# A change to a kernel

A Trainium2 kernel in raw Bass. Each change is traced through the code before it is run; then its result is given, and at the end why.

## The inputs

From the reference program:

~~~python
D_MODEL = 1024
BATCH = 1
SEQ = 256
DEPTH = 2
DEC_BATCH = 8
DEC_SEQ = 8
PAST_LEN = 1024
PAGE_SIZE = 128
D_MIX = D_MODEL
D_A = D_MIX // 2
H_A = 4
DV_A = D_A // H_A
DQK_A = DV_A // 2
D_B = D_MIX - D_A
H_B = 4
DK_B = D_B // H_B
DV_B = D_B // H_B
CONV_W = 4
CHUNK = 64
Q_BLOCK = 128
D_FF = 2816
N_EXPERTS = 8
TOP_K = 2
D_FF_E = 2816
ALPHA = (2 * DEPTH) ** 0.25
BETA_INIT = (8 * DEPTH) ** -0.25
LN_EPS = 1e-5
N_DENSE = (DEPTH + 1) // 2
N_MOE = DEPTH // 2
A_Q = 2 * H_A * DQK_A
A_K = 2 * H_A * DQK_A
A_V = H_A * DV_A
B_QKV = 3 * D_B
B_BETA = H_B
B_DECAY = H_B
B_GATE = D_B
D_IN = A_Q + A_K + A_V + B_QKV + B_BETA + B_DECAY + B_GATE
SPLIT_IDX = (A_Q, A_Q + A_K, A_Q + A_K + A_V, A_Q + A_K + A_V + B_QKV,
             A_Q + A_K + A_V + B_QKV + B_BETA, A_Q + A_K + A_V + B_QKV + B_BETA + B_DECAY)
kernel_name = 'hymba_diffattn_gdn_deepnorm_adaln_step'
~~~

The reference program's inputs, by name, type and shape:

~~~text
x_prompt: float32 [1, 256, 1024]
x_sample: float32 [8, 8, 1024]
cache_k: float32 [2, 80, 128, 4, 128]
cache_v: float32 [2, 80, 128, 4, 128]
state_conv: float32 [2, 8, 3, 1536]
state_delta: float32 [2, 8, 4, 128, 128]
page_table: int32 [8, 8]
c_prompt: float32 [1, 1024]
c_sample: float32 [8, 1024]
w_in: float32 [2, 1024, 3592]
w_out: float32 [2, 1024, 1024]
lam_params: float32 [2, 4, 64]
subln_a: float32 [2, 128]
conv_w: float32 [2, 4, 1536]
a_log: float32 [2, 4]
dt_bias: float32 [2, 4]
norm_b: float32 [2, 128]
ada_w: float32 [2, 1024, 6144]
ada_b: float32 [2, 6144]
ln1_g: float32 [2, 1024]
ln1_b: float32 [2, 1024]
ln2_g: float32 [2, 1024]
ln2_b: float32 [2, 1024]
dense_w_up: float32 [1, 1024, 5632]
dense_w_down: float32 [1, 2816, 1024]
moe_router: float32 [1, 1024, 8]
moe_router_b: float32 [1, 8]
moe_w_up: float32 [1, 8, 1024, 5632]
moe_w_down: float32 [1, 8, 2816, 1024]
~~~

## The kernel

This version passes the check below. Parts that the changes do not touch are left out, as marked.

~~~python
from contextlib import ExitStack
import math
import numpy as np
import concourse.bass as bass
from concourse import mybir
ALU = mybir.AluOpType
ACT = mybir.ActivationFunctionType
AX = mybir.AxisListType
F32 = mybir.dt.float32
I32 = mybir.dt.int32
P = 128
D = 1024
# ... lines 13 to 17 left out
NTOK = SEQ + NS
DEPTH = 2
# ... lines 20 to 31 left out
ALPHA = (2 * DEPTH) ** 0.25
LN_EPS = 1e-5
NEG = -1e30
LAM_INIT = [0.8 - 0.6 * math.exp(-0.3 * l) for l in range(DEPTH)]
# ... lines 36 to 58 left out
C_LOW = C_SEQM + 8
C_ROW = C_LOW + 64
C_IOTA = C_ROW + 3
# ... lines 62 to 67 left out
NC = C_ADD + 9
# ... lines 69 to 110 left out
def constant_tables():
# ... lines 112 to 125 left out
    c[:, C_ROW] = [SLOPE[h] for h in rh]
    c[:, C_ROW + 1] = rm == 0
    c[:, C_ROW + 2] = rm == 1
# ... lines 129 to 149 left out
ARENA = 3 * 512 + 4 * P + 2 * SEQ + PAST + NPAIR * NS + DEPTH * 256 + 12 * 27 + 3 * 512
class Chain:
# ... lines 152 to 159 left out
    def done(self, per, times):
        assert self.n - self.start == per, (self.n - self.start, per)
        self.extra, self.n = 0, self.start + per * times
def trunk_kernel(nc, x_p, x_s, cache_k, cache_v, st_conv, st_delta, ptab, c_p, c_s, w_in, w_out, lam_p,
# ... lines 164 to 166 left out
    with ExitStack() as ctx:
# ... lines 168 to 185 left out
        mod = sb("mod", [P, DEPTH, 48, 9])
        arena = sb("arena", [P, ARENA])
        at = [0]
        def piece(n):
            at[0] += n
            assert at[0] <= ARENA, at[0]
# ... lines 192 to 197 left out
        lamb = piece(DEPTH * 256).rearrange("p (l n) -> p l n", l=DEPTH)
        tail = piece(12 * 27).rearrange("p (f n) -> p f n", f=12)
        kst = piece(3 * 512).rearrange("p (a n) -> p a n", a=3)
        vecT = sb("vecT", [P, 3, P])
        siluC = sb("siluC", [P, KT, 32])
        C = sb("C", [P, NC])
# ... lines 204 to 207 left out
        lnv = sb("lnv", [P, NTOK])
        wba = sb("wba", [P, DEPTH * KT + 3, 8])
# ... lines 210 to 214 left out
        lamw = sb("lamw", [P, DEPTH, 8])
        lamc = sb("lamc", [P, DEPTH, 2])
        adt = sb("adt", [P, 2, DEPTH, H])
        brb = sb("brb", [P, NE])
        pt_sb = sb("pt_sb", [1, NSEQ * NPG], I32)
        rowb = mixT[:, :, :].rearrange("p k t -> p (k t)")[0:27, 0:3 * 512]
        ctmp = sb("ctmp", [P, 2, NTOK])
# ... lines 222 to 224 left out
        def cut(n):
            off[0] += n
            assert off[0] <= REGION, off[0]
# ... lines 228 to 249 left out
        LT2, LM2 = tail.rearrange("p f n -> p (f n)")[:, 0:256], lnv[:, 0:256]
# ... lines 251 to 255 left out
        LM1 = ctmp[:, :, :].rearrange("p a t -> p (a t)")[:, 0:512]
# ... lines 257 to 262 left out
        bbs1 = lamb.rearrange("p l n -> p (l n)")
# ... lines 264 to 268 left out
        PREP = [(Gb0, bbs0, QK0, XT0, None, kd0, PP0, LT0, LM0, X0, PP0), (Gb1, bbs1, QK1, XT1, qd1, kd1, PP1, LT1, LM1, X1, PP1),
# ... lines 270 to 289 left out
        ident = C[:, C_ID:C_ID + P]
        tri = C[:, C_TRI:C_TRI + P]
        def c3(t, a):
            return t[:, :, 0:a] if len(t.shape) == 3 else t.rearrange("p (h t) -> p h t", h=H)[:, :, 0:a]
        s_tab = sem("tables_loaded")
# ... lines 295 to 300 left out
        s_vec = sem("vectors_copied")
# ... lines 302 to 321 left out
        s_hist = sem("history_loaded")
# ... lines 323 to 327 left out
        s_conv = sem("conv_done")
        s_csil = sem("conv_silu")
# ... lines 330 to 333 left out
        s_lam = sem("lambda_ready")
# ... lines 335 to 398 left out
        s_tab2 = sem("late_tables_loaded")
# ... lines 400 to 423 left out
        s_cd = sem("dve_chain")
# ... lines 425 to 454 left out
                    code(leaves[k])
                with eng.Else():
                    chain(k + 1)
            chain(0)
        def wsrc(w, col):
            return w[:, bass.ds(col, CH)].rearrange("(k p) n -> p k n", p=P)
        N_TAB = [0, 0]
        def first_ada(sp, k):
# ... lines 463 to 488 stand in the diff
                sp.dma_start(dst, src).then_inc(s_tab2, 16)
            ld_late(C[:, P:], t_c[:, P:])
            for l in range(DEPTH):
                ld_late(lamb[:, l, :], lam_p[l:l + 1].rearrange("o a b -> o (a b)").to_broadcast([P, 256]))
            ld_late(dP[:], t_dp.rearrange("p (a n) -> p a n", a=2))
            ld_late(dS[:], t_ds)
            ld_late(dN[:], t_dn.rearrange("p (a n) -> p a n", a=NPAIR))
            for l in range(DEPTH):
                ld_late(wba[:, l * KT:(l + 1) * KT, :], w_in[l][:, 3072:3080].rearrange("(k p) n -> p k n", p=P))
                ld_late(adt[:, 0, l, :], a_log[l:l + 1, :].to_broadcast([P, H]))
                ld_late(adt[:, 1, l, :], dt_bias[l:l + 1, :].to_broadcast([P, H]))
            ld_late(wr[:, 0:KT, :], m_r[0].rearrange("(k p) n -> p k n", p=P))
            ld_late(brb[:], m_rb[0:1, :].to_broadcast([P, NE]))
# ... lines 502 to 509 stand in the diff
                sp.dma_start(dst, src).then_inc(full(pos)[0], 16)
            def load_ada(l, q, k):
                pos = ada_pos(l, q, k)
                load(ring[:, pos % RING, :], ada_src(l, q, k), pos)
            for k in range(2, RING):
                first_ada(sp, k)
            for k in range(RING, KT):
                load_ada(0, 0, k)
# ... lines 518 to 528 left out
                    sp.wait_ge(s_chunk, p - RING + 1 + e * MLP_POS)
                    sp.sem_inc(full(p)[0], 16)
            for l in range(DEPTH):
                if l > 0:
                    sp.wait_ge(s_chunk, POS_MLP[l - 1])
                    sp.dma_start(rowb[0:24, :], st_conv[l].rearrange("s r n -> (s r) n")).then_inc(s_hist, 16)
                for c in range(N_WIN):
                    load(chunk(win_pos(l, c)), wsrc(w_in[l], WIN_COLS[c]), win_pos(l, c))
                    if 1 <= c <= KT:
# ... lines 538 to 544 stand in the diff
                    load_ada(l, 2, k)
                def out_weights():
                    for c in range(4):
                        load(chunk(POS_WO[l] + c), wsrc(w_out[l], CH * c), POS_WO[l] + c)
                if l == 0:
                    sp.wait_ge(s_pt, 16)
                else:
                    sp.wait_ge(s_mB, 3 * l)
# ... lines 553 to 567 left out
                if l == 0:
# ... lines 569 to 571 left out
                    sp.dma_start(dP[:], t_dp.rearrange("p (a n) -> p a n", a=2)).then_inc(s_tab2, 16)
                    mlp(dw_up[0], dw_dn[0], POS_MLP[0])
                else:
                    sp.wait_ge(s_route, 1)
                    for i, ranks in enumerate(STAGES):
# ... lines 577 to 579 left out
                        def slot(p, nk, W, src):
                            sp.wait_ge(s_chunk, POS_MLP[1] + ST_POS[i] + p - RING + 1)
                            sp.dma_start(moe_slot(i, p, nk, W), src.rearrange("(k p) n -> p k n", p=P)).then_inc(moe_full(i, p)[0], 16)
# ... lines 583 to 618 left out
        def _(pool):
# ... lines 620 to 627 left out
            nc.gpsimd.memset(wba[:, DEPTH * KT:, :], 0.0).then_inc(s_ones, 1)
            nc.gpsimd.memset(wr[:, KT:, :], 0.0).then_inc(s_ones, 1)
            pool.wait_ge(s_pt, 16)
            def store(dst, src):
                pool.dma_start(dst, src).then_inc(s_out, 16)
            for l in range(DEPTH):
# ... lines 634 to 656 left out
                store(cv_p[l, 0], rowb[0:3, :])
                store(cv_s[l].rearrange("s r n -> (s r) n"), rowb[3:27, :])
# ... lines 659 to 671 left out
            pool.wait_ge(s_out, 16 * 8 * DEPTH)
# ... lines 673 to 679 left out
        def _(pe):
# ... lines 681 to 687 left out
            def ln(n, k0=0, between=None):
                ln_mean(n, range(k0, KT))
                if between:
                    between()
                for k in range(4):
                    if k % 2 == 0:
                        pe.wait_ge(s_sq, 4 * n + k // 2 + 1)
                    mm(ps[:, 1, 0:NTOK], mean1[:], sq[:, k, :], start=(k == 0), stop=False)
                for p in (2, 3):
                    pe.wait_ge(s_sa, 2 * n + p - 1)
                    m = mm(ps[:, 1, 0:NTOK], mean1[:], sq[:, 2 * p, :], start=False, stop=(p == 3))
                m.then_inc(s_mean, 1)
# ... lines 700 to 702 left out
            def fill(n, b):
                for _ in range(n):
                    mm(ps[:, b, 0:P], onesm[:], mean1[:], start=True, stop=True)
# ... lines 706 to 719 left out
            def narrow_rows(n, b):
                pe.wait_ge(s_narc, n + 1)
                for t, (c0, nt) in enumerate(TILES):
                    m = mm(ps[0:nt, b, 8 * t:8 * t + 8], lnv[:, c0:c0 + nt], C[:, C_GRP:C_GRP + 8], start=True, stop=True)
# ... lines 724 to 832 left out
            def turn_columns(bank, src, G, c):
                if G == 4 and c == 2:
                    tr(ps[:, bank, 0:P], src[:, 0:P], ident)
                    return tr(ps[:, bank, P:P + 64], src[0:64, P:2 * P], ident[0:64, 0:64])
                for j in range(GROUPS[c][1] // (G * P)):
                    m = tr(ps[:, bank, j * P:(j + 1) * P], src[:, j * P:(j + 1) * P], ident)
# ... lines 839 to 869 left out
            def down_small(segs, d, i):
                e, d = d // 12, d % 12
                M = segs[1 + e][1]
# ... lines 873 to 944 left out
            def two_experts(segs, i):
                n_act, n_dve = 2 * i, 3 * i
                pack(segs, i)
                for x in range(2):
# ... lines 949 to 991 left out
                    for d0 in range(0, 12, 2):
# ... lines 993 to 1010 left out
                        for d, f0, nf in rows:
                            w = take_moe(i, SIDE * x + 24 + d, nf, D)
                            for f in range(f0, f0 + nf):
                                for r0, nr, b in ([(0, P, 4)] if n == P else TALL[x]):
                                    src = ffS if n == P else ff
                                    for h in range(2):
                                        m = mm(ps[0:nr, b + h, :], src[:, f, r0:r0 + nr], w[:, f - f0, 512 * h:512 * (h + 1)],
                                               start=(f == 0), stop=(f == FT - 1))
                            m.then_inc(s_chunk, 1)
                fill(10, 7)
# ... lines 1021 to 1051 left out
            def vectors():
                pe.wait_ge(s_tab, N_TABLES)
                for b, n in enumerate((100, 96, 64, 72)):
                    m = tr(ps[:, 5, b * P:b * P + n], vrow[0:n, b, :], ident[0:n, 0:n])
                m.then_inc(s_vecT, 1)
            def history(l):
                pe.wait_ge(s_hist, 16 * (l + 1))
                for f in range(12):
                    m = tr(ps[:, 7, 24 * f:24 * f + 24], rowb[0:24, f * P:(f + 1) * P], ident[0:24, 0:24])
                m.then_inc(s_histT, 1)
            def first_rows(ks):
# ... lines 1063 to 1082 stand in the diff
            for l in range(DEPTH):
                if l > 0:
                    ln(4 * l)
                    history(l)
                    fill(10, 3)
                for c in range(N_WIN):
                    w = take(win_pos(l, c))
                    if c >= 3:
# ... lines 1091 to 1098 left out
                if l == 0:
                    pe.wait_ge(s_tab2, N_LATE)
# ... lines 1101 to 1110 left out
                def l2_sums(b):
# ... lines 1112 to 1116 left out
                    for o in range(2):
                        m = mm(ps[:, 6 + o, 0:NTOK], onesm[:], ctmp[:, o, :], start=True, stop=True)
# ... lines 1119 to 1151 left out
                        pe.wait_ge(s_pM, 8 * l + u - 1)
                    for m_ in range(2):
                        r = slice(64 * m_, 64 * m_ + 64)
                        m = mm(ps[:, 2 * (u % 2) + m_, 0:nk], pA[r, h, qt * P:(qt + 1) * P],
                               pA[r, 4 + h, 0:nk], start=True, stop=True)
                    m.then_inc(s_pS, 1)
                scores(0)
                for u, (h, qt) in enumerate(units):
# ... lines 1160 to 1171 stand in the diff
                    for kb in range(qt + 1):
                        m = mm(ps[:, 5, 0:P], va[:, kb, h * P:(h + 1) * P], ptr[:, u % 2, kb * P:(kb + 1) * P],
                               start=(kb == 0), stop=(kb == qt))
                    m.then_inc(s_pV, 1)
                ada_turn(l, 2, 7)
                pe.wait_ge(s_pO, 8 * (l + 1))
                def turn_key(i, n):
                    g = NPAIR * l + i
# ... lines 1180 to 1238 left out
                def turn_out(i):
                    g = NPAIR * l + i
                    for a in range(2):
                        pe.wait_ge(s_ob, 2 * g + a + 1)
                        m = mm(ps[:, 6, 32 * a:32 * (a + 1)], ob[:, a, :], C[:, C_PAIR + 32 * a:C_PAIR + 32 * (a + 1)],
                               start=True, stop=True)
                    m.then_inc(s_oT, 1)
                def tile_sets():
# ... lines 1247 to 1270 left out
                    def turned(k, src):
                        begin(k)
                        for h in range(H):
                            m = tr(unit(h), src[:, h, :], ident)
# ... lines 1275 to 1295 left out
                    X, XT, LM, PP = [[c3(PREP[T][i], P) for T in range(2)] for i in (9, 3, 8, 10)]
# ... lines 1297 to 1300 left out
                    for v in range(1, 7):
                        k = 6 + 6 * v
                        for T in range(2):
                            pe.wait_ge(s_lm, 17 * l + 2 * v + T + 1)
                            product(k + T, LM[T], X[T])
# ... lines 1306 to 1333 left out
                    triT, same = C[0:NS, C_TRIS:C_TRIS + NS], C[0:NS, C_SAME:C_SAME + NS]
# ... lines 1335 to 1444 left out
                def attention_sum(g):
# ... lines 1446 to 1448 left out
                    mm(ps[:, 6 - g % 2, 0:NTOK], onesm[:], ctmp[:, g % 2, :], start=True, stop=True).then_inc(s_os, 1)
# ... lines 1450 to 1459 left out
                fill(4, 3)
                attention_sum(0)
                pe.wait_ge(s_kqc, 2 * (l + 1))
                for h in range(H):
                    for b in range(2):
                        m = mm(ps[:, 0, h * P + 64 * b:h * P + 64 * b + 64], Rsb[:, 512 * b + h * P:512 * b + (h + 1) * P],
                               C[:, C_KQ:C_KQ + 64], start=True, stop=True)
# ... lines 1467 to 1469 left out
                fill(4, 3)
# ... lines 1471 to 1475 left out
                fill(4, 3)
# ... lines 1477 to 1481 left out
                fill(4, 3)
# ... lines 1483 to 1491 left out
                fill(4, 1)
# ... lines 1493 to 1508 left out
                ln(4 * l + 1, 6, lambda: next_rows((0,)))
                next_rows((1, 2, 3))
                if l:
                    fill(10, 3)
                ln(4 * l + 2, 0, lambda: next_rows((4,)))
                next_rows((5, 6, 7))
                if l:
                    fill(10, 3)
                if l == 0:
                    dense()
                else:
                    narrow(wr, 7, 2 * l + 1)
                    narrow_rows(DEPTH, 6).then_inc(s_rt, 1)
# ... lines 1522 to 1538 left out
                    fill(20, 6)
# ... lines 1540 to 1543 left out
                ln(4 * l + 3, 6 if l == 0 else 0)
                if l + 1 < DEPTH:
                    fill(10, 3)
# ... lines 1547 to 1553 left out
        def _(act):
# ... lines 1555 to 1558 left out
            def ln_stats(n):
# ... lines 1560 to 1563 left out
                link(A(lnv[:], ps[:, 1, 0:NTOK], ACT.Ln, bias=cols[:, 0:1]))
                A(rstd[:, 0, :], lnv[:], ACT.Exp, scale=-0.5).then_inc(s_rstd, 1)
# ... lines 1566 to 1573 left out
            def ln_post(n, l, half):
                ln_stats(n)
                for k in range(KT):
                    act.wait_ge(s_xn, 4 * n + k // 2 + 1)
                    c = 32 * half + 8 * l + k
                    A(xT[:, k, :], xc[:, k, :], ACT.Identity, scale=vecT[:, 2, c:c + 1],
                      bias=vecT[:, 2, c + 16:c + 17]).then_inc(s_lnin, 1)
            def rinv(out, psum, scale, bias, last):
# ... lines 1582 to 1587 stand in the diff
            link(A(siluC[:, :, 0:1], cps[:, 0:8].rearrange("p (k o) -> p k o", o=1), ACT.Silu))
            A(siluC[:, :, 1:9], cps[:, 8:72].rearrange("p (s k) -> p k s", k=8), ACT.Silu).then_inc(s_vec, 1)
            A(vecT[:, 0, 0:100], ps[:, 5, 0:100], ACT.Copy).then_inc(s_vec, 1)
            A(vecT[:, 1, 0:96], ps[:, 5, P:P + 96], ACT.Copy).then_inc(s_vec, 1)
            A(vecT[:, 2, 0:64], ps[:, 5, 2 * P:2 * P + 64], ACT.Copy).then_inc(s_vec, 1)
            ln_exp_table()
            def mod_rows(l, q, bank):
                act.wait_ge(s_chunk, ada_pos(l, q, KT - 1) + 1)
                if l or q:
                    act.wait_ge(s_adT, 3 * l + q)
                A(mrow, ps[:, bank, :], ACT.Copy).then_inc(s_adE, 1)
            ln_stats(0)
            for l in range(DEPTH):
                act.wait_ge(s_vec, 4)
# ... lines 1602 to 1611 stand in the diff
                    act.wait_ge(s_conv, 12 * l + f + 1)
                    A(pB[:, f, 0:NTOK], ctmp[:, f % 2, :], ACT.Silu).then_inc(s_csil, 1)
                for c in range(N_WIN):
                    act.wait_ge(s_chunk, win_pos(l, c) + 1)
                    b = 2 * (c % 3)
                    if c < 4:
                        A(pA[:, 2 * c:2 * c + 2, :], ps[:, b:b + 2, 0:NTOK], ACT.Copy,
                          scale=DQK ** -0.5 if c < 2 else 1.0).then_inc(s_pev, 1)
# ... lines 1620 to 1636 left out
                for b in range(5):
                    if b < 4:
                        if b >= 1:
                            act.wait_ge(s_l2s, 4 * l + b)
                        A(ctmp[:], pB[:, 2 * b:2 * b + 2, 0:NTOK], ACT.Square).then_inc(s_l2q, 1)
                    if b >= 1:
                        g = b - 1
                        act.wait_ge(s_l2s, 4 * l + g + 1)
                        if g >= 1:
# ... lines 1646 to 1651 stand in the diff
                link(A(small[:, 60:64], adt[:, 0, l, :], ACT.Exp))
                A(small[:, 36:48].rearrange("p (t e) -> p t e", e=4), small[:, 0:24].rearrange("p (t e) -> p t e", e=8)[:, :, 0:4], ACT.Exp, scale=-1.0).then_inc(s_bta, 1)
                for u in range(8):
                    h, qt = u // 2, u % 2
                    nk = P * (qt + 1)
                    act.wait_ge(s_pM, 8 * l + u + 1)
                    for m_ in range(2):
                        m = A(scb[:, u % 2, 512 * m_:512 * m_ + nk], scb[:, u % 2, 512 * m_:512 * m_ + nk], ACT.Exp,
# ... lines 1660 to 1689 left out
                def pair_exp(i):
                    act.wait_ge(s_sM, NPAIR * l + i + 1)
                    A(scb[:, 0, :], scb[:, 0, :], ACT.Exp, bias=small[:, 108:109], accum_out=small[:, 110:111]).then_inc(s_sE, 1)
# ... lines 1693 to 1707 left out
                def tile_sets():
                    def gate_exp(k, T):
                        act.wait_ge(s_uw, N_SETS * l + k + 1)
                        act.wait_ge(s_gGc, 3 * l + T + 1)
                        A(c3(PREP[T][0], P), c3(ps[:, 7, :], P), ACT.Exp).then_inc(s_unit, 1)
                    def copied(k, dst):
                        act.wait_ge(s_uw, N_SETS * l + k + 1)
                        A(dst, ps[:, 7, :], ACT.Copy).then_inc(s_unit, 1)
                    def decays(T):
                        b = T_SUMS[T]
                        A(PREP[T][6], PREP[T][6], ACT.Exp)
                        A(small[:, b + 8:b + 12], small[:, b + 8:b + 12], ACT.Exp).then_inc(s_gE, 1)
# ... lines 1720 to 1729 left out
                    def out_rstd(k, T):
# ... lines 1731 to 1733 left out
                        A(sGs[T], sGs[T], ACT.Exp, scale=-0.5).then_inc(s_gor, 1)
# ... lines 1735 to 1758 left out
                    A(Gb2, ps[:, 7, 0:256].rearrange("p (h t) -> p h t", h=H), ACT.Exp).then_inc(s_unit, 1)
                    A(QK2[0:NS], QK2[0:NS], ACT.Exp)
                    A(small[0:NS, b + 8:b + 12], small[0:NS, b + 8:b + 12], ACT.Exp).then_inc(s_gE, 1)
# ... lines 1762 to 1837 left out
                def square_out(h):
                    if h >= 2:
                        act.wait_ge(s_os, H * l + h - 1)
                    A(ctmp[:, h % 2, :], oA[:, h, :], ACT.Square).then_inc(s_oq, 1)
# ... lines 1842 to 1868 left out
                A(sG2[:, 0:256], sG2[:, 0:256], ACT.Exp, scale=-0.5).then_inc(s_gor, 1)
# ... lines 1870 to 1894 left out
                def silu_columns(dst, bank, G, c):
                    if G == 4 and c == 2:
                        A(dst[:, 0:P], ps[:, bank, 0:P], ACT.Silu)
                        return A(dst[0:64, P:2 * P], ps[0:64, bank, P:2 * P], ACT.Silu)
                    n = GROUPS[c][1] // G
                    return A(dst[:, 0:n], ps[:, bank, 0:n], ACT.Silu)
                def turned_columns(dst, bank, M, G, c):
                    if G == 4 and c == 2:
                        A(dst[:, 16:20, :], ps[:, bank, 0:P].rearrange("p (g t) -> p g t", g=4), ACT.Copy)
                        return A(dst[:, 20:22, :], ps[:, bank, P:P + 64].rearrange("p (g t) -> p g t", g=2), ACT.Copy)
                    J = GROUPS[c][1] // (G * P)
                    return A(dst[:, 8 * c:8 * c + G * J, :].rearrange("p (g j) t -> p j g t", g=G),
                             ps[:, bank, 0:J * P].rearrange("p (j g t) -> p j g t", j=J, g=G), ACT.Copy)
                def silu_small(segs, g, i):
                    M = segs[1 + g // 3][1]
# ... lines 1910 to 1919 left out
                def turn_small(segs, g, i):
                    M = segs[1 + g // 3][1]
# ... lines 1922 to 1997 left out
                else:
                    act.wait_ge(s_out, 16 * 8 * DEPTH)
# ... lines 2000 to 2003 left out
                    A(small[:, 72:96], small[:, 72:96], ACT.Exp).then_inc(s_rte, 1)
# ... lines 2005 to 2013 left out
        def _(dve):
            V = nc.vector
            link = Chain(dve, s_cd)
            def ln(n, between=None):
                dve.wait_ge(s_mean, 2 * n + 1)
                for p in range(4):
                    V.tensor_tensor(xc[:, 2 * p:2 * p + 2, :], xT[:, 2 * p:2 * p + 2, :],
                                    ps[:, 0:1, 0:NTOK].to_broadcast([P, 2, NTOK]), ALU.subtract).then_inc(s_xc, 1)
                for p in (2, 3):
                    dve.wait_ge(s_sq, 4 * n + p + 1)
                    V.tensor_tensor(sq[:, 2 * p, :], sq[:, 2 * p, :], sq[:, 2 * p + 1, :], ALU.add).then_inc(s_sa, 1)
                dve.wait_ge(s_rstd, n + 1)
                for p in range(4):
                    V.tensor_tensor(xc[:, 2 * p:2 * p + 2, :], xc[:, 2 * p:2 * p + 2, :],
                                    rstd[:, 0:1, :].to_broadcast([P, 2, NTOK]), ALU.mult).then_inc(s_xn, 1)
                    if between:
                        between(p)
# ... lines 2031 to 2035 left out
            def ln_mod(n, l, half):
                def samples(p):
# ... lines 2038 to 2040 left out
                    V.tensor_tensor(t, t, per_seq(l, 24 * half + 2 * p, 2), ALU.add).then_inc(s_hs, 1)
                dve.wait_ge(*mods(l, half))
                if n > 0:
                    ln(n, samples)
# ... lines 2045 to 2048 left out
            def residual(src, k0, l, half, last=True):
# ... lines 2050 to 2052 left out
                for o in range(2):
                    V.scalar_tensor_tensor(out=xT[:, k0 + o, 0:SEQ], in0=src[:, o, 0:SEQ], scalar=mod[:, l, g0 + o, 0:1],
                                           in1=xT[:, k0 + o, 0:SEQ], op0=ALU.mult, op1=ALU.add)
                t = seqs(ctmp[:, :, 0:NS])
                if last:
                    dve.wait_ge(s_lnin, KT * (4 * l + 2 * half + 1) + k0)
                link(V.tensor_tensor(t, seqs(src[:, :, SEQ:NTOK]), per_seq(l, g0, 2), ALU.mult))
                m = V.tensor_tensor(xT[:, k0:k0 + 2, SEQ:], xT[:, k0:k0 + 2, SEQ:], ctmp[:, :, 0:NS], ALU.add)
# ... lines 2061 to 2067 left out
            dve.wait_ge(s_vec, 4)
            def mod_add(l, q, bank):
                dve.wait_ge(s_adT, 3 * l + q + 1)
                for h in range(2):
                    f = 16 * q + 8 * h
                    V.scalar_tensor_tensor(out=mod[:, l, f:f + 8, :], in0=ps[:, bank, 72 * h:72 * h + 72].rearrange("p (f j) -> p f j", j=9),
                                           scalar=1.0 if (q, h) in ((0, 1), (2, 0)) else 0.0,
                                           in1=vecT[:, 0, 48 * l + f:48 * l + f + 8].rearrange("p (f o) -> p f o", o=1).to_broadcast([P, 8, 9]),
                                           op0=ALU.add, op1=ALU.add).then_inc(s_modev, 1)
            ln(0)
            for l in range(DEPTH):
# ... lines 2079 to 2102 stand in the diff
                    dve.wait_ge(s_pev, N_WIN * l + 5 + f // 2)
                    if f >= 2:
                        dve.wait_ge(s_csil, 12 * l + f - 1)
                    smp = pB[:, f, 3 + SEQ:3 + SEQ + 88].rearrange("p (s r) -> p s r", r=11)
                    out_s = ctmp[:, f % 2, SEQ:].rearrange("p (s r) -> p s r", r=DSEQ)
                    out_p = ctmp[:, f % 2, 0:SEQ]
                    wc = lambda i: vecT[:, 1, 48 * l + 12 * i + f:48 * l + 12 * i + f + 1]
                    V.tensor_scalar(out_p, pB[:, f, 0:SEQ], wc(0), None, ALU.mult)
                    link(V.tensor_scalar(out_s, smp[:, :, 0:DSEQ], wc(0), None, ALU.mult))
                    for i in range(1, CW):
                        m = V.scalar_tensor_tensor(out=out_p, in0=pB[:, f, i:i + SEQ], scalar=wc(i), in1=out_p, op0=ALU.mult, op1=ALU.add)
                        m = V.scalar_tensor_tensor(out=out_s, in0=smp[:, :, i:i + DSEQ], scalar=wc(i), in1=out_s, op0=ALU.mult, op1=ALU.add)
# ... lines 2115 to 2120 stand in the diff
                dve.wait_ge(s_ba, l + 1)
                link(V.tensor_copy(small[:, 0:16], ps[:, 7, 0:16]))
                V.tensor_copy(small[0:NS, 16:24], ps[0:NS, 7, 16:24]).then_inc(s_bae, 1)
                dve.wait_ge(s_bae, l + 1)
                ba = small[:, 0:24].rearrange("p (t e) -> p t e", e=8)
                u = small[:, 24:36].rearrange("p (t e) -> p t e", e=4)
                t3 = lambda a: small[:, a:a + 12].rearrange("p (t e) -> p t e", e=4)
                bc3 = lambda t: t.rearrange("p (o e) -> p o e", o=1).to_broadcast([P, 3, H])
                link(V.tensor_tensor(u, ba[:, :, 4:8], bc3(adt[:, 1, l, :]), ALU.add))
# ... lines 2130 to 2155 left out
                V.tensor_copy(rowb[0:27, :].rearrange("p (a n) -> p a n", a=3), ps[0:27, 3:6, :]).then_inc(s_tailc, 1)
                dve.wait_ge(s_bta, l + 1)
                link(V.tensor_scalar(small[:, 36:48], small[:, 36:48], 1.0, None, ALU.add))
                link(V.reciprocal(small[:, 36:48], small[:, 36:48]))
                link(V.scalar_tensor_tensor(out=small[:, 24:36], in0=small[:, 24:36], scalar=0.0, in1=small[:, 48:60],
                                            op0=ALU.max, op1=ALU.add))
                link(V.tensor_tensor(u, u, bc3(small[:, 60:64]), ALU.mult))
                V.tensor_scalar(small[:, 24:36], small[:, 24:36], -1.0, None, ALU.mult).then_inc(s_bt, 1)
                def p_max(uu):
# ... lines 2165 to 2169 left out
                    for m_ in range(2):
                        m = V.scalar_tensor_tensor(out=scb[:, uu % 2, 512 * m_:512 * m_ + nk], in0=dP[:, qt, 0:nk], scalar=SLOPE[h],
                                                   in1=ps[:, 2 * (uu % 2) + m_, 0:nk], op0=ALU.mult, op1=ALU.add)
                    link(m)
                    V.tensor_reduce(small[:, 100 + 4 * (uu % 2):102 + 4 * (uu % 2)],
                                    scb[:, uu % 2, 0:1024].rearrange("p (a n) -> p a n", a=2)[:, :, 0:nk],
                                    AX.X, ALU.max, negate=True).then_inc(s_pM, 1)
                def p_probs(uu):
                    nk = P * (uu % 2 + 1)
                    b = 102 + 4 * (uu % 2)
                    dve.wait_ge(s_pE, 8 * l + uu + 1)
                    link(V.reciprocal(small[:, b:b + 2], small[:, b:b + 2]))
                    link(V.tensor_scalar(small[:, b + 1:b + 2], small[:, b + 1:b + 2], lamc[:, l, 0:1], None, ALU.mult))
                    p1, p2 = scb[:, uu % 2, 0:nk], scb[:, uu % 2, 512:512 + nk]
                    link(V.tensor_scalar(p1, p1, small[:, b:b + 1], None, ALU.mult))
# ... lines 2185 to 2190 stand in the diff
                        p_max(uu + 1)
                    p_probs(uu)
                mod_add(l, 2, 7)
                def pair_first(i):
                    g = NPAIR * l + i
                    dve.wait_ge(s_kmm, 16 * g + 12)
                    if g:
                        dve.wait_ge(s_sT, g)
                    link(V.scalar_tensor_tensor(out=scb[:, 0, 0:512], in0=dS[:, 0:512], scalar=C[:, C_ROW:C_ROW + 1],
                                                in1=ps[:, 2, :], op0=ALU.mult, op1=ALU.add))
                    V.tensor_reduce(small[:, 109:110], scb[:, 0, 0:512], AX.X, ALU.max, negate=True)
                def pair_second(i):
                    g = NPAIR * l + i
                    dve.wait_ge(s_sS, g + 1)
                    V.scalar_tensor_tensor(out=scb[:, 0, 512:PAST], in0=dS[:, 512:PAST], scalar=C[:, C_ROW:C_ROW + 1],
                                           in1=ps[:, 3, :], op0=ALU.mult, op1=ALU.add)
                    link(V.scalar_tensor_tensor(out=scb[:, 0, PAST:PAST + NS], in0=dN[:, i, :],
                                                scalar=C[:, C_ROW:C_ROW + 1], in1=ps[:, 4, 0:NS], op0=ALU.mult, op1=ALU.add))
                    link(V.tensor_reduce(small[:, 108:109], scb[:, 0, 512:], AX.X, ALU.max, negate=True))
                    V.tensor_tensor(small[:, 108:109], small[:, 108:109], small[:, 109:110], ALU.min).then_inc(s_sM, 1)
                def pair_sums(i):
# ... lines 2212 to 2216 left out
                    V.tensor_tensor(small[:, 111:112], small[:, 111:112], lamc[:, l, 1:2], ALU.mult).then_inc(s_sP, 1)
# ... lines 2218 to 2224 left out
                def level_mask(T, v):
                    nt = TILES[T][1]
                    lm = C[0:nt, C_LEV + v * P:C_LEV + v * P + nt].rearrange("p (o t) -> p o t", o=1).to_broadcast([nt, H, nt])
                    V.tensor_tensor(c3(PREP[T][8], nt)[0:nt], c3(PREP[T][7], nt)[0:nt], lm, ALU.mult).then_inc(s_lm, 1)
                def mix(T):
# ... lines 2230 to 2234 left out
                    V.scalar_tensor_tensor(out=mixT[:, 4:8, c0:c0 + nt], in0=oG, scalar=vecT[:, 0, 98 + l:99 + l],
                                           in1=pA[:, 8:12, c0:c0 + nt], op0=ALU.mult, op1=ALU.mult).then_inc(s_mB, 1)
                idb = ident.rearrange("p (o t) -> p o t", o=1).to_broadcast([P, H, P])
                def tile_sets():
# ... lines 2239 to 2241 left out
                    def decay_sums(k, T):
# ... lines 2243 to 2245 left out
                        V.tensor_tensor(small[:, b + 8:b + 12], small[:, b + 4:b + 8], small[:, b:b + 4], ALU.subtract)
                        for h in range(H):
                            m = V.tensor_scalar(DT[:, h, :], unit[:, h, :], small[:, b + h:b + h + 1], 0.0, ALU.subtract, ALU.min)
# ... lines 2249 to 2253 left out
                    def by_decay(k, T, dst):
                        begin(k)
                        V.tensor_tensor(c3(dst, P), unit, c3(PREP[T][6], P), ALU.mult).then_inc(s_unit, 1)
                    def first_level(T):
# ... lines 2258 to 2262 left out
                        V.tensor_tensor(c3(PREP[T][3], P), idb, c3(PREP[T][8], P), ALU.subtract)
                    def less(k, dst):
                        begin(k)
                        V.tensor_tensor(c3(dst, P), c3(dst, P), unit, ALU.subtract).then_inc(s_unit, 1)
# ... lines 2267 to 2283 left out
                    for T in range(2):
                        begin(10 + T)
                        V.tensor_tensor(c3(PREP[T][9], P), idb, unit, ALU.subtract).then_inc(s_unit, 1)
# ... lines 2287 to 2310 left out
                    V.tensor_tensor(small[0:NS, b + 8:b + 12], small[0:NS, b + 4:b + 8], small[0:NS, b:b + 4], ALU.subtract)
                    for h in range(H):
                        m = V.tensor_scalar(DT[:, h, :], half(0)[:, h, :], small[0:NS, b + h:b + h + 1], 0.0, ALU.subtract, ALU.min)
# ... lines 2314 to 2317 left out
                    link(V.tensor_tensor(DT, DT, C[0:NS, C_TRIS:C_TRIS + NS].rearrange("p (o t) -> p o t", o=1).to_broadcast([NS, H, NS]), ALU.mult))
# ... lines 2319 to 2325 left out
                    V.tensor_tensor(XT2_, idb[0:NS, :, 0:NS], c3(LM2, NS)[0:NS], ALU.subtract)
# ... lines 2327 to 2338 left out
                    link(V.tensor_tensor(rT, pB[:, 8:12, P:2 * P], rT, ALU.subtract))
# ... lines 2340 to 2342 left out
                    V.tensor_tensor(X2_, idb[0:NS, :, 0:NS], half(0), ALU.subtract).then_inc(s_unit, 1)
# ... lines 2344 to 2352 left out
                    V.tensor_tensor(X2_, X2_, half(0), ALU.subtract)
                    V.tensor_tensor(XT2_, XT2_, half(1), ALU.subtract).then_inc(s_unit, 1)
# ... lines 2355 to 2364 left out
                    for h in range(H):
                        m = V.scalar_tensor_tensor(out=Sp[:, h, :], in0=Sp[:, h, :], scalar=Gb1[:, h, P - 1:P], in1=unit[:, h, :],
                                                   op0=ALU.mult, op1=ALU.add)
# ... lines 2368 to 2370 left out
                    V.tensor_tensor(XT2_, XT2_, half(0), ALU.subtract).then_inc(s_unit, 1)
# ... lines 2372 to 2399 left out
                def mix_out(h):
                    dve.wait_ge(s_or, H * l + h + 1)
                    V.scalar_tensor_tensor(out=mixT[:, h, :], in0=oA[:, h, :], scalar=lamw[:, l, 5:6], in1=rv[:, h % 2, :],
                                           op0=ALU.mult, op1=ALU.mult).then_inc(s_mA, 1)
                def right_side():
# ... lines 2405 to 2409 left out
                    link(V.tensor_tensor(rT, pB[:, 8:12, SEQ:NTOK], rT, ALU.subtract))
                    V.tensor_tensor(rT, rT, c3(bbs2, nt), ALU.mult).then_inc(s_gRc, 1)
                def masked_keys(h):
                    for half in range(2):
                        m = V.tensor_tensor(kdm[h % 2][half].rearrange("p (s k) -> p s k", s=4),
                                            kd2[:, h:h + 1, :].to_broadcast([P, 4, P]),
                                            C[:, C_SEQM + 4 * half:C_SEQM + 4 * half + 4].rearrange("p (s o) -> p s o", o=1).to_broadcast([P, 4, P]),
                                            ALU.mult)
                    m.then_inc(s_gkm, 1)
                def state_update(h):
                    dve.wait_ge(s_gS, H * l + h + 1)
                    for s in range(NSEQ):
                        V.scalar_tensor_tensor(out=Ss[:, s, h, :], in0=Ss[:, s, h, :], scalar=Gb2[:, h, 8 * s + 7:8 * s + 8],
                                               in1=ps[:, 2 + 2 * (h % 2) + s // 4, (s % 4) * P:(s % 4 + 1) * P], op0=ALU.mult, op1=ALU.add
# ... lines 2424 to 2433 left out
                V.tensor_tensor(c3(oG2, NS), c3(ps[:, 0, :], NS), c3(qd2, NS), ALU.add).then_inc(s_goa, 1)
# ... lines 2435 to 2449 left out
                ln(4 * l + 1)
# ... lines 2451 to 2458 left out
                def select(segs, ids, table, what):
# ... lines 2460 to 2464 left out
                    for t in range(3):
                        for (c0, n), e in zip(segs, ids):
                            col = lambda w: route[:, w, t, bass.ds(e, 1)]
                            m = V.tensor_scalar(table[:, t, c0:c0 + n], C[:, C_IOTA:C_IOTA + n], col(2), col(what), ALU.is_equal, ALU.mult)
# ... lines 2469 to 2488 left out
                def ff_columns(dst, gate, bank, G, c):
                    if G == 4 and c == 2:
                        V.tensor_tensor(dst[:, 0:P], gate[:, 0:P], ps[:, bank, 0:P], ALU.mult)
                        return V.tensor_tensor(dst[0:64, P:2 * P], gate[0:64, P:2 * P], ps[0:64, bank, P:2 * P], ALU.mult)
                    n = GROUPS[c][1] // G
                    return V.tensor_tensor(dst[:, 0:n], gate[:, 0:n], ps[:, bank, 0:n], ALU.mult)
                def ff_small(segs, g, i):
                    M = segs[1 + g // 3][1]
# ... lines 2497 to 2499 left out
                    if G == 1:
                        nt = GROUPS[c][1] // P
                        dst = stores[g // 3][:, 8 * c:8 * c + nt, 0:M]
                        m = V.tensor_tensor(dst, dst, ps[:, 6:8, :].rearrange("p b (u n) -> p (b u) n", u=4)[:, 0:nt, 0:M], ALU.mult)
# ... lines 2504 to 2535 left out
                def two_experts(segs, i, ids):
                    select(segs, ids, SelG, 1).then_inc(s_prepg, 1)
                    for x in range(2):
                        n = segs[x][1]
                        for c in range(3):
# ... lines 2541 to 2547 left out
                            elif n == P:
                                dst = ffS[:, 8 * c:8 * c + nt, :]
                                m = V.tensor_tensor(dst, dst, ps[:, 2:4, :].rearrange("p b (u n) -> p (b u) n", u=4)[:, 0:nt, :], ALU.mult)
# ... lines 2551 to 2566 left out
                def stage(i):
# ... lines 2568 to 2576 left out
                    for k in range(KT if i < N_ST - 1 else 0):
                        dve.wait_ge(s_cb, KT * i + k + 1)
                        dve.wait_ge(s_fa, KT * (i + 1))
                        V.tensor_tensor(mixT[:, k, :], mixT[:, k, :], ps[:, k, 0:NTOK], ALU.add).then_inc(s_fa, 1)
# ... lines 2581 to 2587 left out
                else:
                    V.memset(route[:], 0.0)
                    V.memset(small[:, 64:96], 0.0)
                    dve.wait_ge(s_nar, DEPTH + 1)
                    V.tensor_copy(lnv[:], ps[:, 7, 0:NTOK]).then_inc(s_narc, 1)
                    dve.wait_ge(s_narc, DEPTH + 1)
                    dve.wait_ge(s_rt, 1)
                    lg = small[:, 72:96].rearrange("p (t e) -> p t e", e=8)
                    V.tensor_tensor(lg[:, 0:2, :], ps[:, 6, 0:16].rearrange("p (t e) -> p t e", e=8),
                                    brb[:].rearrange("p (o e) -> p o e", o=1).to_broadcast([P, 2, 8]), ALU.add)
                    link(V.tensor_tensor(small[0:NS, 88:96], ps[0:NS, 6, 16:24], brb[0:NS, :], ALU.add))
                    sel = route[:, 0, :, 0:NE]
                    pw3 = ctmp[:, 0, 0:192].rearrange("p (t i j) -> p t i j", t=3, i=8)
                    pw4 = ctmp[:, 1, 0:192].rearrange("p (t i j) -> p t i j", t=3, i=8)
                    low = C[:, C_LOW:C_LOW + 64]
# ... lines 2603 to 2607 left out
                    link(V.tensor_tensor(pw3, pw3, pw4, ALU.add))
                    link(V.tensor_reduce(sel, pw3, AX.X, ALU.add))
                    V.tensor_scalar(sel, sel, 2.0, None, ALU.is_lt).then_inc(s_sel, 1)
                    dve.wait_ge(s_sel, 1)
                    link(V.tensor_reduce(small[:, 64:67], lg, AX.X, ALU.max))
                    mx = small[:, 64:67].rearrange("p (t o) -> p t o", o=1).to_broadcast([P, 3, 8])
                    V.tensor_tensor(lg, lg, mx, ALU.subtract).then_inc(s_rtm, 1)
                    dve.wait_ge(s_pos, 1)
                    link(V.tensor_copy(small[:, 0:8], ps[:, 7, 24:32]))
                    pw = ctmp[:, 0, 0:64].rearrange("p (i j) -> p i j", i=8)
                    pw2 = ctmp[:, 1, 0:64].rearrange("p (i j) -> p i j", i=8)
                    pick = ctmp[:, 1, 64:64 + 17 * 8].rearrange("p (i j) -> p i j", j=8)
                    worth = ctmp[:, 0, 64:64 + 17 * 8].rearrange("p (i j) -> p i j", j=8)
# ... lines 2621 to 2626 left out
                    link(V.tensor_tensor(pw, pw, pw2, ALU.add))
                    link(V.tensor_reduce(small[:, 8:16], pw, AX.X, ALU.add))
# ... lines 2629 to 2631 left out
                    place = C[:, C_QV:C_QV + 17].rearrange("p (q o) -> p q o", o=1).to_broadcast([P, 17, 8])
                    number = C[:, C_IOTA:C_IOTA + 8].rearrange("p (o e) -> p o e", o=1).to_broadcast([P, 8, 8])
# ... lines 2634 to 2636 left out
                    link(V.tensor_reduce(small[:, 16:33], worth, AX.X, ALU.add))
                    V.tensor_scalar(order[:], small[:, 16:24], -1.0, None, ALU.add).then_inc(s_route, 1)
                    link(V.tensor_tensor(small[:, 33:42], small[:, 24:33], C[:, C_LIM:C_LIM + 9], ALU.is_gt))
                    link(V.tensor_tensor(small[:, 33:42], small[:, 33:42], C[:, C_ADD:C_ADD + 9], ALU.mult))
                    link(V.tensor_reduce(small[:, 48:51], small[:, 33:42].rearrange("p (i j) -> p i j", i=N_ST), AX.X, ALU.add))
                    V.tensor_copy(cls[:, 0:N_ST], small[:, 48:51]).then_inc(s_route, 1)
                    dve.wait_ge(s_out, 16 * 8 * DEPTH)
# ... lines 2644 to 2648 left out
                    link(V.tensor_reduce(small[:, 64:67], lg, AX.X, ALU.add))
# ... lines 2650 to 2656 left out
                ln(4 * l + 3)
# ... lines 2658 to 2665 left out
_OUTS = [(1, SEQ, D), (NSEQ, DSEQ, D), (DEPTH, 1, SEQ, H, P), (DEPTH, 1, SEQ, H, P), (DEPTH, 1, 3, 1536), (DEPTH, 1, H, P, P),
         (DEPTH, NSEQ, DSEQ, H, P), (DEPTH, NSEQ, DSEQ, H, P), (DEPTH, NSEQ, 3, 1536), (DEPTH, NSEQ, H, P, P)]
# ... lines 2668 to 2682 left out
~~~

## The check

Each version is built for the chip and then run in the instruction-level simulator with its race detector on. The run must end, and the outputs must be finite and agree with the reference within bounds. A version can fail by a data race, a semaphore race, a deadlock, NaN or inf, wrong values, a read of memory that it has not written, or a refusal by the build. The simulator fills memory that was never written with NaN and refuses most reads of bytes that still belong to an earlier tile.

## Change 1, to the kernel above

~~~diff
--- before.py
+++ after.py
@@ -463,26 +463,27 @@
             sp.dma_start(chunk_rows(k), ada_src(0, 0, k)).then_inc(full(k)[0], 16)
         def chunk_rows(pos):
             return ring[:, pos % RING, :]
-        def tables(sp):
-            def ld(dst, src):
-                N_TAB[0] += 16
-                sp.dma_start(dst, src).then_inc(s_tab, 16)
+        def first_loads(sp):
             sp.dma_start(C[:, 0:P], t_c[:, 0:P]).then_inc(s_x[0], 16)
             for i in range(2):
                 n0, n1 = 512 * i, 512 * (i + 1)
                 sp.dma_start(xrow[:, 0:2, n0:n1], x_p[0][:, n0:n1].rearrange("(a p) n -> p a n", p=P)).then_inc(s_x[i], 16)
                 sp.dma_start(xrow[0:NS, 2, n0:n1], x_s.rearrange("s t n -> (s t) n")[:, n0:n1]).then_inc(s_x[i], 16)
+            for k in range(2):
+                first_ada(sp, k)
+            sp.dma_start(rowb[0:24, :], st_conv[0].rearrange("s r n -> (s r) n")).then_inc(s_hist, 16)
+        def tables(act):
+            def ld(dst, src):
+                N_TAB[0] += 16
+                act.dma_start(dst, src).then_inc(s_tab, 16)
             ld(vrow[0:8, 3, :], c_p.rearrange("a (f p) -> (a f) p", p=P))
             ld(vrow[8:72, 3, :], c_s.rearrange("a (f p) -> (a f) p", p=P))
             ld(vrow[0:96, 0, :], ada_b.rearrange("l (f p) -> (l f) p", p=P))
-            for k in range(2):
-                first_ada(sp, k)
             ld(vrow[96:98, 0, :], subln)
             ld(vrow[98:100, 0, :], norm_b)
             ld(vrow[0:96, 1, :], conv_w.rearrange("l w (f p) -> (l w f) p", p=P))
             for n, v in enumerate((ln1_g, ln1_b, ln2_g, ln2_b)):
                 ld(vrow[16 * n:16 * n + 16, 2, :], v.rearrange("l (f p) -> (l f) p", p=P))
-            sp.dma_start(rowb[0:24, :], st_conv[0].rearrange("s r n -> (s r) n")).then_inc(s_hist, 16)
         def late_tables(sp):
             def ld_late(dst, src):
                 N_TAB[1] += 16
@@ -502,8 +503,7 @@
         N_TABLES, N_LATE = 16 * 10, 16 * 14
         @block.sync
         def _(sp):
-            tables(sp)
-            assert N_TAB[0] == N_TABLES, N_TAB
+            first_loads(sp)
             sp.dma_start(pt_sb[:], ptab.rearrange("(o a) b -> o (a b)", o=1)).then_inc(s_pt, 16)
             def load(dst, src, pos, e=0):
                 sp.wait_ge(s_chunk, pos - RING + 1 + e * MLP_POS)
@@ -538,7 +538,7 @@
                         load_ada(l, 1, c - 1)
                     if l == 0 and c == 3:
                         late_tables(sp)
-                        assert N_TAB == [N_TABLES, N_LATE], N_TAB
+                        assert N_TAB[1] == N_LATE, N_TAB
                 for c in range(2):
                     load(chunk(POS_VO[l] + c), wsrc(w_in[l], 1024 + CH * c), POS_VO[l] + c)
                 for k in range(KT):
@@ -1063,20 +1063,20 @@
                 for k in ks:
                     ada_rows(0, 0, k, 6)
             pe.wait_ge(s_ones, 2)
-            fill(12, 7)
+            fill(20, 7)
             pe.wait_ge(s_ones, 10)
             pe.wait_ge(s_x[0], 48)
             for k in range(4):
                 x_block(k)
+            vectors()
             for k in range(4):
                 ln_mean(0, (k,))
-                if k == 3:
-                    vectors()
                 x_block(k + 4)
-            def early_rows():
-                pe.wait_ge(s_vec, 4)
-                first_rows(range(4))
-            ln(0, 4, early_rows)
+                if k == 2:
+                    pe.wait_ge(s_vec, 4)
+                    first_rows((0,))
+            first_rows((1,))
+            ln(0, 4, lambda: first_rows((2, 3)))
             first_rows(range(4, KT))
             history(0)
             ada_turn(0, 0, 5)
@@ -1160,12 +1160,14 @@
                     if u + 1 < 8:
                         scores(u + 1)
                     ada_rows(l, 2, u, 7)
+                    fill(5, 6)
                     pe.wait_ge(s_pA, 8 * l + u + 1)
                     if u >= 1:
                         pe.wait_ge(s_pTc, 8 * l + u)
                     for kb in range(qt + 1):
                         m = tr(ps[:, 4, kb * P:(kb + 1) * P], scb[:, u % 2, kb * P:(kb + 1) * P], ident)
                     m.then_inc(s_pT, 1)
+                    fill(2, 6)
                     pe.wait_ge(s_pTc, 8 * l + u + 1)
                     if u >= 1:
                         pe.wait_ge(s_pO, 8 * l + u)
@@ -1582,6 +1584,8 @@
                 act.wait_ge(*last)
                 link(A(lnv[:, 0:psum.shape[-1]], psum, ACT.Ln, scale=scale, bias=cols[:, 1:2]))
                 return A(out, lnv[:, 0:psum.shape[-1]], ACT.Exp, scale=-0.5, **({"bias": bias} if bias is not None else {}))
+            tables(act)
+            assert N_TAB[0] == N_TABLES, N_TAB
             act.wait_ge(s_vecT, 1)
             act.wait_ge(s_ones, 10)
             cps = ps[:, 5, 3 * P:3 * P + 72]
@@ -1602,10 +1606,6 @@
                 if l == 0:
                     mod_rows(0, 0, 6)
                 ln_mod(4 * l, l, 0)
-                act.wait_ge(s_tab2, N_LATE)
-                if l == 0:
-                    act.wait_ge(s_lam, 1)
-                    A(lamw[:, :, 2:4], lamw[:, :, 0:2], ACT.Exp).then_inc(s_lam, 1)
                 act.wait_ge(s_histT, l + 1)
                 A(pBs[:, :, :, 0:3], ps[:, 7, 0:288].rearrange("p (f s r) -> p f s r", f=12, r=3), ACT.Copy).then_inc(s_histc, 1)
                 def conv_silu(f):
@@ -1646,6 +1646,10 @@
                             act.wait_ge(s_l2d, 4 * l + g)
                         link(A(rstd[:], ps[:, 6:8, 0:NTOK], ACT.Ln, bias=cols[:, 1:2]))
                         A(rstd[:], rstd[:], ACT.Exp, scale=-0.5, **({"bias": cols[:, 2:3]} if g < 2 else {})).then_inc(s_l2r, 1)
+                act.wait_ge(s_tab2, N_LATE)
+                if l == 0:
+                    act.wait_ge(s_lam, 1)
+                    A(lamw[:, :, 2:4], lamw[:, :, 0:2], ACT.Exp).then_inc(s_lam, 1)
                 act.wait_ge(s_btd, l + 1)
                 link(A(small[:, 48:60], small[:, 48:60], ACT.Exp, scale=-1.0))
                 link(A(small[:, 48:60], small[:, 48:60], ACT.Ln, bias=cols[:, 3:4]))
@@ -2079,24 +2083,6 @@
                 if l == 0:
                     mod_add(0, 0, 5)
                 ln_mod(4 * l, l, 0)
-                dve.wait_ge(s_tab2, N_LATE)
-                if l == 0:
-                    for d in range(DEPTH):
-                        for a in range(2):
-                            link(V.tensor_tensor(ctmp[:, 0, 0:64], lamb[:, d, 128 * a:128 * a + 64], lamb[:, d, 128 * a + 64:128 * a + 128], ALU.mult))
-                            m = V.tensor_reduce(lamw[:, d, a:a + 1], ctmp[:, 0, 0:64], AX.X, ALU.add)
-                            if (d, a) != (DEPTH - 1, 1):
-                                link(m)
-                    m.then_inc(s_lam, 1)
-                    dve.wait_ge(s_lam, 2)
-                    for d in range(DEPTH):
-                        link(V.tensor_tensor(lamw[:, d, 4:5], lamw[:, d, 3:4], lamw[:, d, 2:3], ALU.subtract))
-                        link(V.tensor_scalar(lamc[:, d, 0:1], lamw[:, d, 4:5], -LAM_INIT[d], None, ALU.add))
-                        link(V.scalar_tensor_tensor(out=lamc[:, d, 1:2], in0=C[:, C_ROW + 2:C_ROW + 3], scalar=lamc[:, d, 0:1],
-                                                    in1=C[:, C_ROW + 1:C_ROW + 2], op0=ALU.mult, op1=ALU.add))
-                        m = V.tensor_scalar(lamw[:, d, 5:6], vecT[:, 0, 96 + d:97 + d], 1.0 - LAM_INIT[d], None, ALU.mult)
-                    m.then_inc(s_lam, 1)
-                    dve.wait_ge(s_lam, 3)
                 dve.wait_ge(s_histc, l + 1)
                 link(V.memset(pB[:, :, 0:3], 0.0))
                 for f in range(12):
@@ -2115,6 +2101,15 @@
                         if i < CW - 1:
                             link(m)
                     m.then_inc(s_conv, 1)
+                dve.wait_ge(s_tab2, N_LATE)
+                if l == 0:
+                    for d in range(DEPTH):
+                        for a in range(2):
+                            link(V.tensor_tensor(ctmp[:, 0, 0:64], lamb[:, d, 128 * a:128 * a + 64], lamb[:, d, 128 * a + 64:128 * a + 128], ALU.mult))
+                            m = V.tensor_reduce(lamw[:, d, a:a + 1], ctmp[:, 0, 0:64], AX.X, ALU.add)
+                            if (d, a) != (DEPTH - 1, 1):
+                                link(m)
+                    m.then_inc(s_lam, 1)
                 mod_add(l, 1, 7)
                 dve.wait_ge(s_nar, l + 1)
                 V.tensor_copy(lnv[:], ps[:, 6, 0:NTOK]).then_inc(s_narc, 1)
@@ -2185,6 +2180,16 @@
                     V.scalar_tensor_tensor(out=p1, in0=p2, scalar=small[:, b + 1:b + 2], in1=p1, op0=ALU.mult, op1=ALU.add).then_inc(s_pA, 1)
                 if l:
                     dve.wait_ge(s_tab2, N_LATE + 16)
+                else:
+                    dve.wait_ge(s_lam, 2)
+                    for d in range(DEPTH):
+                        link(V.tensor_tensor(lamw[:, d, 4:5], lamw[:, d, 3:4], lamw[:, d, 2:3], ALU.subtract))
+                        link(V.tensor_scalar(lamc[:, d, 0:1], lamw[:, d, 4:5], -LAM_INIT[d], None, ALU.add))
+                        link(V.scalar_tensor_tensor(out=lamc[:, d, 1:2], in0=C[:, C_ROW + 2:C_ROW + 3], scalar=lamc[:, d, 0:1],
+                                                    in1=C[:, C_ROW + 1:C_ROW + 2], op0=ALU.mult, op1=ALU.add))
+                        m = V.tensor_scalar(lamw[:, d, 5:6], vecT[:, 0, 96 + d:97 + d], 1.0 - LAM_INIT[d], None, ALU.mult)
+                    m.then_inc(s_lam, 1)
+                    dve.wait_ge(s_lam, 3)
                 p_max(0)
                 for uu in range(8):
                     if uu + 1 < 8:
~~~

### Trace

1. The hunks, in order.
 - SP's first loads are split: `first_loads(sp)` keeps C, xrow, two ada chunks and `rowb` (s_x, full, s_hist). `tables(act)` issues the ten vrow loads from ACT (s_tab).
 - `first_loads(sp)` replaces the call in the SP block. The N_TAB assert there goes, and the late assert narrows to `N_TAB[1]`.
 - PE start: fill 12→20 in bank 7. `vectors()` moves up (bank 5), and `first_rows` is split around `ln(0, 4, ...)` (bank 6).
 - PE attention: `fill(5, 6)` and `fill(2, 6)` per unit, in bank 6.
 - ACT start: `tables(act)` and its assert.
 - ACT: the s_tab2 wait and the lambda Exp (lamw, s_lam) move from before the convolution to after the l2 loop.
 - DVE: the s_tab2 wait and the first lambda part (ctmp[:, 0, 0:64], lamw) move from before the convolution to after it. The second part (lamc, lamw) moves to just before `p_max(0)`.

2. Counts. `tables` has c_p, c_s, ada_b, subln, norm_b, conv_w and four norm vectors: ten loads, 160 = N_TABLES. PE waits for the full 160, so partial DMA counts cannot satisfy it. The Trainium skill's DMA page allows HWDGE from ACT as from SP. The ACT block is traced after the SP block, so `N_TAB[0]` is 0 when SP's late assert runs, and that assert now looks only at `N_TAB[1]`. C's identity goes to s_x[0]: C plus two xrow loads make 48, matching `pe.wait_ge(s_x[0], 48)`. This closes.

3. History. `rowb[0:24, :]` is still loaded once with +16 on s_hist, and PE's `history(0)` waits 16. It is issued by SP earlier than before, but rowb is a view of mixT, and no printed earlier line touches mixT. It closes on the printed lines.

4. PE start. Does `pe.wait_ge(s_vec, 4)` inside the loop make a cycle? ACT must issue the tables, then wait s_vecT 1 and s_ones 10, then make four increments on s_vec. PE issues `vectors()` before the loop, and `vectors()` waits only on s_tab. The printed ACT lines before those copies do not wait on ln work, so no cycle is visible. `vectors()` writes bank 5, which ACT reads up to the fourth s_vec increment. The banks of `x_block` are left out, so a clash there cannot be decided. `first_rows` covers 0, 1, 2–3 and 4–7, in order, in bank 6: each k once.

5. PE fills in attention. Could `fill(5, 6)` at u=0 meet ACT's `A(rstd[:], ps[:, 6:8, 0:NTOK], ACT.Ln, ...)`? The line just before it, `ada_rows(l, 2, u, 7)`, writes bank 7, which that same Ln reads. Whatever orders bank 7 in the passing kernel therefore also orders bank 6 against it. The other printed reader of bank 6 is the DVE copy `V.tensor_copy(lnv[:], ps[:, 6, 0:NTOK])`, which increments s_narc, and PE's narrow_rows waits for s_narc before going on. Bank 6 is none of the score banks 0–3, the transpose bank 4 or the product bank 5. No fault is visible here.

6. The s_lam chain. Increments: DVE's first part → 1; ACT waits 1, does Exp, → 2; DVE waits 2, second part → 3, then waits 3. Can ACT's later position block DVE? ACT reaches its lambda Exp after the l2 loop and before its `s_bta` increment, and DVE waits `s_bta, l + 1` before it reaches `s_lam, 2`. DVE's increment to 1 comes right after the convolution, before anything printed that needs ACT's Exp. No cycle shows. lamc is written before `p_max(0)`, and `p_probs` reads it after the s_lam 3 wait. Its first printed uses all come later.

7. adt and C. DVE reads `adt[:, 1, l, :]` after its moved s_tab2 wait. ACT reads `adt[:, 0, l, :]` after its own moved wait. Both waits still precede the reads, and they ask for the full 16*14.

8. ctmp at the new place of the first lambda part. The convolution alternates halves: `out_p = ctmp[:, f % 2, 0:SEQ]`. ACT consumes each with `A(pB[:, f, 0:NTOK], ctmp[:, f % 2, :], ACT.Silu).then_inc(s_csil, 1)` after `s_conv, 12 * l + f + 1`. DVE's guard is `if f >= 2: dve.wait_ge(s_csil, 12 * l + f - 1)`. With l = 0:
 - f=0, 1: no wait; halves 0 and 1.
 - f=2: s_csil ≥ 1, so silu 0 is done; half 0 may be overwritten.
 - f=6: s_csil ≥ 5, so silu 4 is done; half 0.
 - f=10: s_csil ≥ 9, so silu 8 is done; half 0.
 - f=11: s_csil ≥ 10, so silu 9 is done; half 1.
After f=11, DVE knows only that silus 0–9 have ended. Silu 10 reads `ctmp[:, 0, :]` and silu 11 reads `ctmp[:, 1, :]`; neither has been waited for.

9. The next DVE instruction is now `link(V.tensor_tensor(ctmp[:, 0, 0:64], lamb..., ALU.mult))`, preceded only by `dve.wait_ge(s_tab2, N_LATE)`. Is silu 10 ordered before this write by any other route? s_tab2 is raised by SP's DMAs, issued at `l == 0 and c == 3`. The loads in front of them wait on s_chunk, which PE increments. Silu 10 cannot start until conv 10, which waits `s_pev` ≥ 10, far later in the stream. The late tables cannot carry an order from silu 10. `link` waits on DVE's own s_cd. So bytes ctmp[:, 0, 0:64] are written by DVE while ACT may still be reading them for f=10. If ACT lags, columns 0–63 of channel block 10 also become wrong.

10. Did the old order protect this? The lambda part came before the first convolution write, on the same engine, and DVE waited `s_lam` 2 and 3 before going on. ACT's first convolution read came after it through s_conv. The move removes exactly that protection.

11. A second exposure on the same bytes. ACT's l2 loop starts with `A(ctmp[:], pB[:, 2 * b:2 * b + 2, 0:NTOK], ACT.Square)`, and for b=0 no printed wait precedes it. ACT's `s_lam, 1` wait used to stand before this loop and now stands after it. DVE's products and reduces on ctmp[:, 0, 0:64] follow conv 11, and s_conv 12 says nothing about them. Lines just before the loop are left out and may hold a wait, so this one is only possible.

12. Weighing. Counts, the s_lam chain and the fills close on the printed lines; the x_block banks remain undecided. The fault of step 9 rests wholly on printed lines: the last s_csil wait is 10, and silu 10 raises it to 11. No wait lies between, so the write-after-read is unordered on every schedule, whichever access happens first in time. A race detector should flag it before any comparison of values. The forecast is a data race on ctmp[:, 0, 0:64] between the DVE lambda product and ACT's Silu of f=10, with the Square of step 11 as a second candidate.

Verdict before the run: it fails with a data race (chance of passing: 6 in 100).

### Result

The version failed with a data race.

~~~text
RaceCondition: Single-core race (core 0)
READ(ctmp) without proper synchronization with prior op WRITE(ctmp) which is DVE instruction #133, but this READ is only synchronized with DVE instructions through #118.
Prior Instruction I-26184 : DVE TensorTensor wait:S[dve_chain]>=47 out=[dt.float32@ctmp_set:[[640, 128], [1, 64]]] in=[dt.float32@arena_set+4224:[[6212, 128], [1, 64]], dt.float32@arena_set+4288:[[6212, 128], [1, 64]]] op=AluOpType.mult  update:S[dve_chain]++1
Current Instruction I-23866 : ACT Activation wait:S[conv_done]>=11 out=[dt.float32@big_set+7320:[[8016, 128], [1, 320]]] in=[dt.float32@ctmp_set:[[640, 128], [1, 320]], 0, 1, 0] func=ActivationFunctionType.Silu  update:S[conv_silu]++1
~~~

## Trying a fix

Step 9 found it: DVE #133, the lambda product, writes `ctmp` columns 0–63; ACT's Silu of f=10 (`conv_done>=11`, 320 columns) is ordered only through DVE #118. Step 11's Square touches the same scratch, so products placed in spent `lamb` columns cure both.

~~~diff
--- before.py
+++ after.py
@@ -2106,6 +2106,6 @@
                     for d in range(DEPTH):
                         for a in range(2):
-                            link(V.tensor_tensor(ctmp[:, 0, 0:64], lamb[:, d, 128 * a:128 * a + 64], lamb[:, d, 128 * a + 64:128 * a + 128], ALU.mult))
-                            m = V.tensor_reduce(lamw[:, d, a:a + 1], ctmp[:, 0, 0:64], AX.X, ALU.add)
+                            link(V.tensor_tensor(lamb[:, d, 128 * a:128 * a + 64], lamb[:, d, 128 * a:128 * a + 64], lamb[:, d, 128 * a + 64:128 * a + 128], ALU.mult))
+                            m = V.tensor_reduce(lamw[:, d, a:a + 1], lamb[:, d, 128 * a:128 * a + 64], AX.X, ALU.add)
                             if (d, a) != (DEPTH - 1, 1):
                                 link(m)
~~~

The lambda part no longer touches `ctmp`, so neither the Silus nor the Square can meet it. The full `s_tab2` wait orders the loads before the in-place products, each of which is read once after its `link`; no count or space changes. `bbs1` reuses these bytes later, likely well after `s_lam`. The remaining risk is a second fault hidden in the moved `vectors()` or the new bank 6 fills, whose neighbours are partly left out. Chance of passing: 82 in 100.

The patched version passed the check.

The run confirms the in-place products: no race on `ctmp` or `lamb` is left, and the version ends with right values in the simulator; it was not run on a chip. The patch cures the fault, and adds no wait and gives up no overlap. It spends only four 64-column blocks of `lamb`. That `bbs1` reuses them well after `s_lam` was a guess at left-out lines. No run tested a moved hunk alone.

## Why change 1 failed

The rule comes from the message and from the Trainium skill's architecture page, which calls unsynchronised concurrent access to the same memory a real hazard. In the passing kernel the products stood before the convolution, and DVE's waits for `s_lam` 2 and 3 followed them. A chip could also give wrong values; the version was not run on one.

The trace in hindsight. The forecast was right. Steps 8 and 9 decided it: the guard at f=11 reaches s_csil 10, and Silu 10 raises it to 11.

Step 5 is false in "The other printed reader of bank 6 is the DVE copy". Also printed are `mod_rows(0, 0, 6)`, the routing add on `ps[:, 6, 0:16]` and `ff_small` on `ps[:, 6:8, :]`. Its bank 7 argument does not depend on that.

Steps 4 and 11 leave left-out lines open. The patched version keeps the moved loads, fills and waits and passes, which settles step 4's doubt for the simulator. It does not decide whether the Square of step 11 raced in change 1, since the products left `ctmp`.

To carry over. When a block that borrows a scratch buffer moves behind a double-buffered loop, find the last consumer count that the writing engine has waited for, since the loop's own guard can leave the final two reads outstanding.
